# A change to a kernel

A Trainium2 kernel in Tile for eight cores. Each change is traced through the code before it is run; then its result is given, and at the end why.

## The inputs

From the reference program:

~~~python
D_MODEL = 1024
BATCH = 1
SEQ = 1024
DEPTH = 1
HEAD_DIM = 64
DIFF_HEADS = 4
DIFF_WIDTH = DIFF_HEADS * 2 * HEAD_DIM
NSA_HEADS = 8
NSA_KV_HEADS = 2
NSA_GROUP = NSA_HEADS // NSA_KV_HEADS
NSA_WIDTH = NSA_HEADS * HEAD_DIM
NSA_KV_WIDTH = NSA_KV_HEADS * HEAD_DIM
CMP_BLOCK = 32
CMP_STRIDE = 16
CMP_HIDDEN = 128
SEL_BLOCK = 64
SEL_TOPN = 16
WINDOW = 512
N_GATES = 3 * NSA_HEADS
Q_BLOCK = 128
SEL_Q_BLOCK = 32
MIX_WIDTH = DIFF_WIDTH + NSA_WIDTH
D_FF = -(-8 * D_MODEL // (3 * 256)) * 256
N_ALIBI = DIFF_HEADS + NSA_HEADS
LN_EPS = 1e-5
RMS_EPS = 1e-5
NEG_INF = -1e30
DEEPNORM_ALPHA = (2.0 * DEPTH) ** 0.25
DEEPNORM_BETA = (8.0 * DEPTH) ** -0.25
OFF_DQ = 0
OFF_DK = OFF_DQ + DIFF_WIDTH
OFF_DV = OFF_DK + DIFF_WIDTH
OFF_NQ = OFF_DV + DIFF_WIDTH
OFF_CK = OFF_NQ + NSA_WIDTH
OFF_CV = OFF_CK + NSA_KV_WIDTH
OFF_SK = OFF_CV + NSA_KV_WIDTH
OFF_SV = OFF_SK + NSA_KV_WIDTH
OFF_WK = OFF_SV + NSA_KV_WIDTH
OFF_WV = OFF_WK + NSA_KV_WIDTH
N_IN = OFF_G + N_GATES
~~~

The reference program's inputs, by name, type and shape, before any split over the cores:

~~~text
x: bfloat16 [1, 1024, 1024]
w_in: bfloat16 [1, 1024, 2840]
diff_lq1: bfloat16 [1, 64]
diff_lk1: bfloat16 [1, 64]
diff_lq2: bfloat16 [1, 64]
diff_lk2: bfloat16 [1, 64]
diff_subln_g: bfloat16 [1, 128]
cmp_pe_k: bfloat16 [1, 32, 64]
cmp_w1_k: bfloat16 [1, 2048, 128]
cmp_w2_k: bfloat16 [1, 128, 64]
cmp_pe_v: bfloat16 [1, 32, 64]
cmp_w1_v: bfloat16 [1, 2048, 128]
cmp_w2_v: bfloat16 [1, 128, 64]
w_out: bfloat16 [1, 1024, 1024]
ln1_g: bfloat16 [1, 1024]
ln1_b: bfloat16 [1, 1024]
w_gate: bfloat16 [1, 1024, 2816]
w_up: bfloat16 [1, 1024, 2816]
w_down: bfloat16 [1, 2816, 1024]
ln2_g: bfloat16 [1, 1024]
ln2_b: bfloat16 [1, 1024]
~~~

## The kernel

This version passes the check below. Parts that the changes do not touch are left out, as marked.

~~~python
import contextlib
import numpy as np
import ml_dtypes
import concourse.bass as bass
from concourse import mybir
from concourse.replica_groups import get_cc_xor_peer_info
F32 = mybir.dt.float32
BF = mybir.dt.bfloat16
ACT = mybir.ActivationFunctionType
ALU = mybir.AluOpType
GROUPS = [list(range(8))]
ALPHA = 2.0 ** 0.25
NEG = float(np.float32(ml_dtypes.bfloat16(-1e30)))
# ... lines 14 to 17 left out
    return {}
def _split3(a):
    a = a.astype(np.float64)
    out = []
    for _ in range(3):
        t = a.astype(ml_dtypes.bfloat16)
        out.append(t)
        a = a - t.astype(np.float64)
    return np.stack(out)
def _tables():
    slopes = (2.0 ** (-8.0 * (np.arange(12) + 1) / 12)).astype(np.float32).astype(np.float64)
    aux = np.ones((8, 2, 12, 1024), ml_dtypes.bfloat16)
    pos = np.arange(1024)
    for c in range(8):
        for k, sl in enumerate((slopes[c // 2], slopes[4 + c])):
            aux[c, k, 0:3] = _split3(-8 * sl * pos)
            aux[c, k, 9:12] = _split3(8 * sl * pos)
    n = np.arange(63)
    p, f = np.arange(128)[:, None], np.arange(128)[None, :]
    tri_a = np.where(f > p, NEG, 0.0)
    tri_c = np.where(f <= p, NEG, 0.0)
    eye = np.eye(128)
    cm = np.concatenate([eye, tri_a, tri_c], 1).astype(ml_dtypes.bfloat16)
    mc = np.where((16 * n + 31)[None, :] <= pos[:, None], 0.0, NEG)
    mc = mc.reshape(8, 128, 63).transpose(1, 0, 2).reshape(128, 504)
    ah = float(ml_dtypes.bfloat16(ALPHA))
    cm2 = np.concatenate([eye * ah, eye * (ALPHA - ah), mc], 1).astype(ml_dtypes.bfloat16)
    n = np.arange(64)
    mcT = np.where((16 * n + 31 + (n == 63) * 9999)[:, None] <= pos[None, :], 0.0, -1e30).astype(ml_dtypes.bfloat16)
    return aux, cm, cm2, mcT
def kernel(tc, ins, outs):
    nc = tc.nc
    out = outs[0]
    PE, V, S, G, SP = nc.tensor, nc.vector, nc.scalar, nc.gpsimd, nc.sync
    aux_np, cm_np, cm2_np, mcT_np = _tables()
    aux_d = nc.inline_tensor(aux_np, name="tab_aux")
# ... lines 54 to 57 left out
    pid = nc.sync.partition_id()
    pid_v = nc.vector.partition_id()
    pid_g = nc.gpsimd.partition_id()
    with contextlib.ExitStack() as es:
        cst = es.enter_context(tc.sbuf_pool(name="cst", bufs=1))
        p1s = contextlib.ExitStack()
        wk = p1s.enter_context(tc.sbuf_pool(name="a1", bufs=1))
        psA = contextlib.ExitStack()
        ps = psA.enter_context(tc.psum_pool(name="ps", bufs=1))
        phase = [0]
        def big():
            if phase[0]:
                return ps.tile([128, 512], F32, name="s", tag="s", bufs=4)
            return ps.tile([128, 1024], F32, name="big", tag="big", bufs=3)
        def sm(shape, dt=F32, tag="o"):
            return ps.tile(shape, dt, name=tag, tag=tag, bufs=1)
        def after(a, b, cls=mybir.DependencyClass.NoSync):
            tc.add_manual_dep(a.ins, b.ins.name, mybir.DependencyInfo(cls, mybir.DependencyReason.DATA), reason="queue order")
            return a
        chunks = [(c, min(512, DFF - c)) for c in range(0, DFF, 512)]
        wgu = [cst.tile([128, 2, 8, 512], BF, name="wgu%d" % i, tag="wgu%d" % i) for i in range(4)]
        w_o = cst.tile([128, 8, 1024], BF, name="w_o")
        cm = cst.tile([128, 384], BF, name="cm")
        ident, triA, triC = [cm[:, 128 * k:128 * k + 128] for k in range(3)]
# ... lines 82 to 89 left out
        lncf = cst.tile([128, 2, 8], F32, name="lncf")
        mhalf = cst.tile([128, 8], F32, name="mhalf")
        snd_d = cst.tile([128, 8, 128], BF, name="snd_d")
        rcv_d = cst.tile([128, 8, 128], BF, name="rcv_d")
        snd_n = cst.tile([128, 8, 64], BF, name="snd_n")
        rcv_n = cst.tile([128, 8, 64], BF, name="rcv_n")
        xT = wk.tile([128, 8, 1024], BF, name="xT", tag="xT", bufs=1)
        wA = wk.tile([128, 8, 128], BF, name="wA")
        wB = wk.tile([128, 8, 128], BF, name="wB")
        wV = wk.tile([128, 8, 164], BF, name="wV")
        xs = [wk.tile([128, 4608], BF, name="x_sb", tag="PT%d" % b, bufs=1)[:, 0:4096].rearrange("p (b d) -> p b d", b=4) for b in range(2)]
        ksnd = wk.tile([128, 1024], BF, name="ksnd", tag="ksnd", bufs=1)[0:64, :]
# ... lines 102 to 104 left out
        qD, kD = [wk.tile([128, 1024], BF, name=n) for n in ("qD", "kD")]
        dvx = wk.tile([128, 8, 129], BF, name="dvx")
        w1 = wk.tile([128, 2, 16, 128], BF, name="w1")
# ... lines 108 to 111 left out
        mcT = wk.tile([128, 1024], BF, name="mcT")
        qC, qS, qW, kS, kW = [wk.tile([128, 1024], BF, name=n) for n in ("qC", "qS", "qW", "kS", "kW")]
# ... lines 114 to 116 left out
        xr = x[0, :, :].rearrange("(b p) d -> p b d", p=128)
        def ldx(b):
            SP.dma_start(out=xs[b // 4][:, b % 4:b % 4 + 2, :], in_=xr[:, b:b + 2, :])
        def ldw(dst, off, n):
            SP.dma_start(out=dst, in_=w_in[0, :, bass.ds(off, n)].rearrange("(k p) c -> p k c", p=128))
        grp, r, hd = pid // 4, pid % 4, pid // 2
        SP.dma_start(out=cm[:], in_=cm_d[:, :])
        ldx(0)
# ... lines 125 to 133 stand in the diff
        S.activation(dsq[:, 0:1], dsq[:, 3:4], ACT.Exp)
        dyn = wk.tile([128, 16], BF, name="dyn")
        V.memset(dyn[:], 0.0)
        V.tensor_copy(dyn[:, 8:9], dyn[:, bass.ds((pid_v // 4) * 4, 1)])
# ... lines 138 to 149 stand in the diff
        for t in mz:
            G.memset(t[:], 0.0)
        hh = wk.tile([128, 2, 128], BF, name="hh")
        kcT = wk.tile([128, 128], BF, name="kcT")
        vc = wk.tile([128, 65], BF, name="vc")
        mC = wk.tile([128, 8, 128], BF, name="mC")
        G.memset(mC[:], 0.0)
        G.memset(hh[:], 0.0)
        G.memset(kcT[:], 0.0)
        G.memset(kcT[64:65, 0:63], 1.0)
        G.memset(vc[:, 64:65], 0.0)
        G.memset(vc[0:64, 64:65], 1.0)
        G.memset(mhalf[:], -0.5)
        epsc = cst.tile([128, 1], F32, name="epsc")
        G.memset(epsc[:], 1e-5)
        G.memset(dvx[:, :, 128:129], 1.0)
        G.memset(svx[:, :, 64:65], 1.0)
        G.memset(wvx[:, :, 64:65], 1.0)
        for t, k, q in ((qD, 0, 0), (kD, 0, 6), (qS, 1, 0), (kS, 1, 6), (kW, 1, 6), (qW, 1, 0)):
            SP.dma_start(out=t[65:71, :], in_=aux_d[bass.ds(pid, 1), k, q:q + 6, :].rearrange("a r c -> (a r) c"))
        ldw(wV[:, :, 0:128], hd * 128 + OFF_DV, 128)
        ldw(wV[:, :, 128:160], grp * 64 + (r % 2) * 32 + (r // 2) * 256 + OFF_SV, 32)
        ldw(wV[:, :, 160:163], pid * 3 + OFF_G, 3)
        def ldcmp(k, nm):
            SP.dma_start(out=w2[:, 64 * k:64 * k + 64], in_=ins["cmp_w2_" + nm][0, :, :])
            SP.dma_start(out=pe[16 * k:16 * k + 16, :], in_=ins["cmp_pe_" + nm][0, :, :].rearrange("(c a) d -> c (a d)", a=2))
        ldcmp(0, "k")
        ldcmp(1, "v")
        SP.dma_start(out=cm2[:], in_=cm2_d[:, :])
        SP.dma_start(out=mcT[0:64, :], in_=mcT_d[:, :])
        SP.dma_start(out=xo[:], in_=x[0, bass.ds(pid * 128, 128), :])
        for k, nm in enumerate(("diff_lq1", "diff_lk1", "diff_lq2", "diff_lk2")):
            SP.dma_start(out=lqs[:, k, :], in_=ins[nm][0:1, :].to_broadcast([128, 64]))
        SP.dma_start(out=lnc[:, 0, :], in_=ins["ln1_g"][0, :].rearrange("(k p) -> p k", p=128))
        SP.dma_start(out=lnc[:, 1, :], in_=ins["ln1_b"][0, :].rearrange("(k p) -> p k", p=128))
        SP.dma_start(out=subg[:], in_=ins["diff_subln_g"][0, :].rearrange("(p a) -> p a", a=1))
        wor = ins["w_out"][0, :, :].rearrange("(k p) c -> p k c", p=128)
        wr = [ins[nm][0, :, :].rearrange("(k p) c -> p k c", p=128) for nm in ("w_gate", "w_up")]
        def gu(ci):
            c, n = chunks[ci]
            return [(wgu[ci][:, a, k:k + 4, 0:n], wr[a][:, k:k + 4, c:c + n]) for k in (0, 4) for a in range(2)]
        def first(ap):
            return ap[0:1, 0, 0:1]
        pieces = [(w1[:, k, :, :], ins["cmp_w1_" + nm][0, :, :].rearrange("(c p) h -> p c h", p=128)) for k, nm in enumerate(("k", "v"))]
        pieces += [(w_o[:, k:k + 2, :], wor[:, k:k + 2, :]) for k in range(0, 8, 2)]
        for ci in range(4):
            pieces += gu(ci)
# ... lines 197 to 217 stand in the diff
                for k in range(8):
                    PE.matmul(pt[:, b - b0, :], lhsT=xT[:, k, b * 128:(b + 1) * 128], rhs=wV[:, k, 0:163], start=(k == 0), stop=(k == 7))
            m = b1 - b0
            V.tensor_copy(vsnd[:, b0:b1, :], pt[:, 0:m, 128:160])
            V.tensor_copy(dvx[:, b0:b1, 0:128], pt[:, 0:m, 0:128])
            V.tensor_copy(gt[:, b0:b1, :], pt[:, 0:m, 160:163])
        def keep(ap, pattern, cm, op):
            pin(G.affine_select(out=ap, in_=ap, pattern=pattern, compare_op=op, fill=0.0, base=0, channel_multiplier=cm))
        lastp = [None]
        def pin(op):
            if lastp[0] is not None:
                after(op, lastp[0])
            lastp[0] = op
            return op
        def ring():
            Task.nring += 1
            b = (Task.nring - 1) % 6 * 1024
            return PTN[:, b:b + 1024]
        class Task:
            cnt = nring = 0
# ... lines 238 to 243 stand in the diff
            def p1(s):
                i, n = s.i, s.n
# ... lines 246 to 258 stand in the diff
            def pm(s):
                mp = sm([128, 128], tag="mp")
                i = s.i
                PE.matmul(mp[:], lhsT=s.mz[:], rhs=ident, start=True, stop=True)
# ... lines 263 to 280 stand in the diff
            def pv(s, o, vx, dv):
                for j in range(s.lo, s.i + 1):
                    a = (j - s.lo) * 128
                    PE.matmul(o, lhsT=s.PT[:, a:a + 128], rhs=vx[:, j, 0:dv + 1], start=(j == s.lo), stop=(j == s.i))
        class Pair:
            def __init__(s, qT, kT, win):
                s.qT, s.kT = qT, kT
                s.t = [Task(qT, kT, i, win, None) for i in (0, 1)]
            def p1(s):
                sp = big()
                for i, o in ((1, 0), (0, 256)):
# ... lines 292 to 302 stand in the diff
            def pm(s):
                mp = sm([128, 256], tag="mp")
                for i in range(2):
                    PE.matmul(mp[:, i * 128:(i + 1) * 128], lhsT=s.t[i].mz[:], rhs=ident, start=True, stop=True)
                S.copy(s.qT[64:65, 0:256], mp[64:65, :])
# ... lines 308 to 332 stand in the diff
        PTN = wk.tile([128, 6144], BF, name="PTN", tag="xT", bufs=1)
        D, off = [], 0
        for i in range(8):
            D.append(Task(qD, kD, i, False, PTD[:, off:off + (i + 1) * 128]))
            off += (i + 1) * 128
        seq = list(D)
        for i in range(7, 1, -1):
            seq += [Task(qS, kS, i, False, None), Task(qW, kW, i, True, None)]
        seq += [Pair(qS, kS, False), Pair(qW, kW, True)]
        st = {}
        gv = (pid_v // 4) * 4
        gvg = (pid_g // 4) * 4
        def share(dst, k, cut=0, E=V, g=gv):
            E.tensor_copy(dst, kall[:, bass.ds(g + k, 1), cut:1024].rearrange("p a t -> p (a t)"))
# ... lines 347 to 349 left out
        def pvD(i):
            o = sm([128, 2, 129])
            for a in range(2):
                D[i + a].pv(o[:, a, :], dvx, 128)
            rr = rl[:, i:i + 2, 0:1]
            V.reciprocal(rr, o[:, :, 128:129])
            for a in range(2):
                S.activation(snd_d[:, i + a, :], o[:, a, 0:128], ACT.Identity, scale=rl[:, i + a, 0:1])
        def pvN(i0):
            o = sm([128, 2, 2, 65]) if i0 else big()[:, 0:260].rearrange("p (a b c) -> p a b c", a=2, b=2)
            for a in (1, 0):
                i = i0 + a
                L, W = (seq[22 - 2 * i], seq[23 - 2 * i]) if i > 1 else (seq[20].t[i], seq[21].t[i])
                L.pv(o[:, a, 0, :], svx, 64)
                W.pv(o[:, a, 1, :], wvx, 64)
            rr = rl[:, i0:i0 + 2, 1:3]
            rec = V.reciprocal(rr, o[:, :, :, 64])
            if i0 == 0:
                after(rec, st["odn_i"])
            V.tensor_tensor(out=rr, in0=rr, in1=gt[:, i0:i0 + 2, 1:3], op=ALU.mult)
            if i0 > 2:
                V.tensor_tensor(out=accN[:, i0:i0 + 2], in0=o[:, :, :, 0:64], in1=rr.rearrange("p a (b c) -> p a b c", c=1).to_broadcast([128, 2, 2, 64]), op=ALU.mult)
                V.tensor_tensor(out=accN[:, i0:i0 + 2, 0, :], in0=accN[:, i0:i0 + 2, 0, :], in1=accN[:, i0:i0 + 2, 1, :], op=ALU.add)
                return
            for b in range(2):
                for a in (1, 0):
                    st["snd"] = V.scalar_tensor_tensor(out=(accN[:, i0 + a, 0, :], snd_n[:, i0 + a, :])[b], in0=o[:, a, b, 0:64], scalar=rl[:, i0 + a, 1 + b:2 + b],
                                                       in1=(acc[:, i0 + a, :], accN[:, i0 + a, 0, :])[b], op0=ALU.mult, op1=ALU.add)
        def cmp_1():
            peT = wk.tile([128, 32], BF, name="peT")
            ptp = sm([128, 32], BF)
# ... lines 381 to 398 stand in the diff
            V.tensor_tensor(out=h2[:], in0=hx[:], in1=hx[:], op=ALU.mult)
            V.tensor_scalar(h2[:], h2[:], 0.044715, 1.0, op0=ALU.mult, op1=ALU.add)
            V.tensor_tensor(out=h2[:], in0=h2[:], in1=hx[:], op=ALU.mult)
            st["hx"], st["h2"] = hx, h2
        def cmp_3():
            S.activation(st["h2"][:], st["h2"][:], ACT.Tanh, scale=float(np.sqrt(2.0 / np.pi)))
        def cmp_4():
            hx, h2 = st["hx"], st["h2"]
            V.tensor_scalar(h2[:], h2[:], 1.0, 0.5, op0=ALU.add, op1=ALU.mult)
            V.tensor_tensor(out=hh[:, :, 0:63], in0=h2[:], in1=hx[:], op=ALU.mult)
        def cmp_5():
            kp = sm([128, 2, 64])
            PE.matmul(kp[:, 0, 0:63], lhsT=w2[:], rhs=hh[:, 0, 0:63], start=True, stop=True)
            PE.matmul(kp[:, 1, :], lhsT=hh[:, 1, :], rhs=w2[:, 64:128], start=True, stop=True)
            V.tensor_copy(kcT[0:64, 0:63], kp[0:64, 0, 0:63])
            V.tensor_copy(vc[:, 0:64], kp[:, 1, :])
        def cmp_6():
# ... lines 416 to 422 stand in the diff
            PTc = wk.tile([128, 1024], BF, name="PTc")
            V.memset(PTc[:, 0:31], 0.0)
            st["PTc"] = PTc
            for i in range(8):
                PE.matmul(mp[:, i * 128:(i + 1) * 128], lhsT=mC[:, i, :], rhs=ident, start=True, stop=True)
            S.copy(qC[64:65, 0:512], mp[64:65, 0:512])
            V.tensor_copy(qC[64:65, 512:1024], mp[64:65, 512:1024])
        def cmp_8():
# ... lines 431 to 438 stand in the diff
            o = big()[:, 0:260].rearrange("p (a c) -> p a c", a=4)
            for a in range(4):
                PE.matmul(o[:, a, :], lhsT=PTc[:, (i0 + a) * 128:(i0 + a + 1) * 128], rhs=vc[:], start=True, stop=True)
            rr = rl[:, i0:i0 + 4, 3:4]
            V.tensor_scalar(rr, o[:, :, 64:65], 1e-30, None, op0=ALU.max)
            V.reciprocal(rr, rr)
            V.tensor_tensor(out=rr, in0=rr, in1=gt[:, i0:i0 + 4, 0:1], op=ALU.mult)
            V.tensor_tensor(out=acc[:, i0:i0 + 4, :], in0=o[:, :, 0:64], in1=rr.to_broadcast([128, 4, 64]), op=ALU.mult)
        oT = cst.tile([128, 8, 128], BF, name="oT")
        def lamf():
            lscr = wk.tile([128, 64], F32, name="lscr")
            for k in range(2):
                V.scalar_tensor_tensor(out=lscr[:], in0=lqs[:, 2 * k, :], scalar=1.0, in1=lqs[:, 2 * k + 1, :], op0=ALU.mult, op1=ALU.mult, accum_out=lam[:, k:k + 1])
            S.activation(lam[:, 0:2], lam[:, 0:2], ACT.Exp)
            V.tensor_tensor(out=lam[:, 2:3], in0=lam[:, 1:2], in1=lam[:, 0:1], op=ALU.subtract)
            V.tensor_scalar(lam[:, 3:4], lam[:, 2:3], -0.2, None, op0=ALU.add)
            V.tensor_scalar(subgf[:], subg[:], 0.8, None, op0=ALU.mult)
            V.tensor_copy(lncf[:], lnc[:])
        def rms_steps():
            od = wk.tile([128, 4, 128], F32, name="od")
            rd = rcv_d[:].rearrange("p (h c) e -> p h c e", c=2)
            pin(G.tensor_tensor(out=od[:], in0=rd[:, :, 1, :], in1=lam[:, 3:4].rearrange("p (h a) -> p h a", a=1).to_broadcast([128, 4, 128]), op=ALU.mult))
            yield
            pin(G.tensor_tensor(out=od[:], in0=od[:], in1=rd[:, :, 0, :], op=ALU.add))
# ... lines 463 to 484 left out
        def rms_b():
            odn = st["odn"]
            tp = big().bitcast(BF)[:, 0:512].rearrange("p (h t) -> p h t", h=4)
            for h in range(4):
                PE.transpose(tp[:, h, :], odn[:, h, :], ident)
            S.activation(oT[:, 0:4, :], tp, ACT.Identity, scale=subgf[:])
        ccs = contextlib.ExitStack()
        cc = ccs.enter_context(tc.collective(replica_groups=GROUPS, shared_outs=[kall[:], vall[:], rcv_d[:], rcv_n[:]], sems=4))
        i1 = cc.remote_dma_broadcast_einops(kall[:], ksnd, remote_sem=cc.sems[0], repeat="R p f -> S p R f")
        cc.wait_inc(cc.sems[0], i1, acquire=[kall[:]])
        def exchange():
            for k in range(2):
                share(ck2[0:64, k, :], k, 0, G, gvg)
                share(ck2[64:128, k, 0:1023], k, 1, G, gvg)
            i2 = cc.remote_dma_broadcast_einops(vall[:].rearrange("p r b c -> p r (b c)"), vsnd[:].rearrange("p b c -> p (b c)"), remote_sem=cc.sems[1], repeat="R p f -> S p R f")
            cc.wait_inc(cc.sems[1], i2, acquire=[vall[:]])
        def ext_k():
            share(kS[0:64, :], 2)
            share(kW[0:64, :], 3)
        def ext_v():
            for dst, k in ((svx, 0), (wvx, 2)):
                V.tensor_copy(dst[:, :, 0:64].rearrange("p b (a c) -> p b a c", a=2), vall[:, bass.ds(gv + k, 2), :, :].rearrange("p a b c -> p b a c"))
        def a2a(dst, src, k):
            st["inc%d" % k] = cc.remote_dma_broadcast_einops(dst[:], src[:], remote_sem=cc.sems[k], rearrange="R P S F -> S P R F")
        def a2a_w(dst, k):
            cc.wait_inc(cc.sems[k], st["inc%d" % k], acquire=[dst[:]])
        def gates():
            S.activation(gt[:], gt[:], ACT.Exp, scale=-1.0)
            V.tensor_scalar(gt[:], gt[:], 1.0, None, op0=ALU.add)
            V.reciprocal(gt[:], gt[:])
        def addN(i0, E):
# ... lines 516 to 531 stand in the diff
            if 1 <= k:
                seq[k - 1].pm()
                if k != 3 and len(pieces) > 2:
                    feed(seq[k - 1].red)
            if 2 <= k:
                seq[k - 2].p2()
            for f in extra.get(k, ()):
                f()
            rms({14: 1, 15: 1, 16: 1, 17: 2}.get(k, 0))
# ... lines 541 to 549 stand in the diff
            if k < 23:
                seq[k - 1].pm()
                if len(pieces) > 2:
                    feed(seq[k - 1].red)
            for j in {19: (16,), 20: (17,), 21: (18,), 22: (19, 20)}.get(k, ()):
                seq[j].p2()
# ... lines 556 to 566 stand in the diff
        S.activation(dsq[:, 0:1], snd_n[:, 0, 0:1], ACT.Sqrt, scale=0.0, bias=epsc[:])
        last = [None]
        def ld(out, in_):
            d = SP.dma_start(out=out, in_=in_)
            if last[0] is not None:
                after(d, last[0])
            last[0] = d
        for dst, src in pieces:
            ld(dst, src)
            after(last[0], st["snd"], mybir.DependencyClass.Sync)
        p1s.close()
# ... lines 578 to 589 stand in the diff
                PE.matmul(t[:], lhsT=lhsT, rhs=rhs, start=True, stop=True)
        spin(3, ident, snd_n[:].rearrange("p a b -> p (a b)"))
        wgu += [wk.tile([128, 2, 8, n], BF, name="wgu%d" % ci) for ci, n in ((4, 512), (5, 256))]
        w_d = [wk.tile([128, 4, 1024], BF, name="w_d%d" % i) for i in range(6)]
        lnr = wk.tile([128, 4, 1024], BF, name="lnr")
        for dst, src in gu(4):
            ld(dst, src)
        for k, nm in enumerate(("ln1_g", "ln1_b", "ln2_g", "ln2_b")):
            ld(lnr[:, k, :], ins[nm][0:1, :].to_broadcast([128, 1024]))
# ... lines 599 to 601 left out
                ld(w_d[i][:, k % 4:k % 4 + 2, :], wdr[:, k:k + 2, :])
        ldd(0)
        ldd(1)
        for dst, src in gu(5):
            ld(dst, src)
        for i in range(2, 6):
            ldd(i)
        tp = bank("tp", (128, 4, 128), BF)
# ... lines 610 to 620 stand in the diff
            mv = wk.tile([128, 5], F32, name="mv" + name)
            V.bn_aggr(mv[:, 0:2], st[:].rearrange("p a b -> p (a b)"))
            S.activation(mv[:, 2:3], mv[:, 1:2], ACT.Sqrt, bias=epsc[:])
            V.reciprocal(mv[:, 3:4], mv[:, 2:3])
# ... lines 625 to 652 stand in the diff
            for k in range(k0, k1):
                PE.matmul(fo[j][:], lhsT=hT[:, k, :], rhs=w_d[k // 4][:, k % 4, c0:c1], start=(k == 0), stop=(k == 21))
# ... lines 655 to 666 stand in the diff
            if 2 <= ci < 5:
                for j in range(3):
                    down(ci * 4 - 8, ci * 4 - 4, j)
        S.activation(dsq[:, 2:3], sg[:, 0:1], ACT.Sqrt, scale=0.0, bias=epsc[:])
        y2 = [wk.tile([128, 512], F32, name="y2%d" % h) for h in range(2)]
        st2 = wk.tile([128, 4, 6], F32, name="st2")
        def tail(i, j, c0, c1):
            h, o = fcol[j][0] // 512, fcol[j][0]
            y = y2[h][:, (o + c0) % 512:(o + c0) % 512 + c1 - c0]
            V.scalar_tensor_tensor(out=y, in0=xra[:, o + c0:o + c1], scalar=ALPHA, in1=fo[j][:, c0:c1], op0=ALU.mult, op1=ALU.add)
# ... lines 677 to 679 left out
        tail(1, 0, 256, 512)
        for j in (1, 2):
            down(12, 22, j)
            tail(1 + j, j, 0, 256)
        mv2, nmr2 = ln_finish(st2, "2")
        z = [wk.tile([128, 512], BF, name="z%d" % h) for h in range(2)]
        zt = [wk.tile([128, 512], BF, name="zt%d" % h) for h in range(2)]
# ... lines 687 to 698 stand in the diff
                if rank:
                    peer = get_cc_xor_peer_info(arm.logical, rank, node_id_4=arm.node_id_4)
                    for h in range(2):
                        cc.remote_dma(zall[:, rank, h * 512:(h + 1) * 512], z[h][:], remote_sem=cc.sems[h],
                                      pid=peer.peer_pid, routing_id=peer.peer_routing_id, dma_engine_mask=peer.peer_dma_mask)
                else:
                    cc.wait_entry_barrier(synchronizes=[zall[:]])
# ... lines 706 to 710 left out
        for h in range(2):
            sl = slice(h * 512, (h + 1) * 512)
            ld(out[0, 128:1024, sl].rearrange("(r p) f -> p r f", p=128), zall[:, 1:8, sl])
~~~

## The check

Each version is built for the chip and then run in the instruction-level simulator with its race detector on. The run must end, and the outputs must be finite and agree with the reference within bounds. A version can fail by a data race, a semaphore race, a deadlock, NaN or inf, wrong values, a read of memory that it has not written, or a refusal by the build. The simulator fills memory that was never written with NaN and refuses most reads of bytes that still belong to an earlier tile. Tile gives a tile its slot at its first write; tiles of one tag take their slots in the order in which the code first writes them, while other ready work may be reordered; a deadlock over slots is found when the kernel is built.

## Change 1, to the kernel above

~~~diff
--- before.py
+++ after.py
@@ -125,9 +125,9 @@
         ldx(2)
         ldw(wA[:, :, 0:64], pid * 64 + OFF_DQ, 64)
         ldw(wA[:, :, 64:128], pid * 64 + OFF_DK, 64)
-        ldx(4)
         ldw(wB[:, :, 0:64], pid * 64 + OFF_NQ, 64)
         ldw(wB[:, :, 64:128], grp * 64 + r * 128 + (r // 3) * 128 + OFF_CK, 64)
+        ldx(4)
         ldx(6)
         dsq = cst.tile([128, 4], F32, name="dsq")
         V.memset(dsq[:], 1.0)
@@ -138,12 +138,10 @@
         G.tensor_copy(dyn[:, 9:10], dyn[:, bass.ds((pid_g // 4) * 4, 1)])
         wup = wk.tile([128, 512], BF, name="wup")
         V.memset(wup[:], 0.0)
+        mark0 = len(nc.cur_bb.bb.instructions)
         wps = big()
         for k in range(8):
             PE.matmul(wps[:, 0:512], lhsT=wup[:, 0:128], rhs=wup[:], start=True, stop=True)
-        for t in (qD, kD, qS, kS, kW, qC, qW):
-            V.memset(t[64:128, :], 0.0)
-        G.memset(mcT[64:128, :], 0.0)
         for t in (kD, kS, kW):
             G.memset(t[64:65, :], 1.0)
         mz = [wk.tile([128, 128], BF, name="mz%d" % i) for i in range(6)]
@@ -197,21 +195,18 @@
         def feed(m):
             dst, src = pieces.pop(0)
             after(SP.dma_start(out=dst, in_=src), m, mybir.DependencyClass.Sync)
-        def xpose(b, tag, prev=None):
+        def xpose(b, tag, cp):
             pt = sm([128, 8, 128], BF, tag=tag) if tag != "big" else big()[:, 0:512].bitcast(BF).rearrange("p (k t) -> p k t", k=8)
             for k in range(8):
-                t = PE.transpose(pt[:, k, :], xs[b // 4][:, b % 4, k * 128:(k + 1) * 128], ident)
-                if prev is not None:
-                    after(t, prev)
-            cp = V.tensor_copy if b % 2 == 0 else S.copy
+                PE.transpose(pt[:, k, :], xs[b // 4][:, b % 4, k * 128:(k + 1) * 128], ident)
             cp(xT[:, :, b * 128:(b + 1) * 128], pt[:])
-        def projT(w, h, dsts, cp):
+        def projT(w, cuts, dsts, cp):
             pt = big()
-            for k in range(8):
-                mm = PE.matmul(pt[:, 0:512], lhsT=w[:, k, :], rhs=xT[:, k, h * 512:(h + 1) * 512], start=(k == 0), stop=(k == 7))
+            for c0, c1 in zip(cuts, cuts[1:]):
+                for k in range(8):
+                    PE.matmul(pt[:, c0 % 512:c0 % 512 + c1 - c0], lhsT=w[:, k, :], rhs=xT[:, k, c0:c1], start=(k == 0), stop=(k == 7))
             for lo, dst in dsts:
-                cp(dst[0:64, h * 512:(h + 1) * 512], pt[lo:lo + 64, 0:512])
-            return mm
+                cp(dst[0:64, cuts[0]:cuts[-1]], pt[lo:lo + 64, 0:512])
         def projV(b0, b1, tag):
             pt = sm([128, 3, 163], tag=tag)
             for b in range(b0, b1):
@@ -238,6 +233,7 @@
             def __init__(s, qT, kT, i, win, PT):
                 s.__dict__.update(locals())
                 s.ring = PT is None
+                s.pmask = s.ring or i >= 4
                 s.lo = max(0, i - 4) if win else 0
                 s.n = (i - s.lo + 1) * 128
                 s.far = win and i >= 4
@@ -246,13 +242,13 @@
                 s.mz = mz[Task.cnt % 6]
                 s.mcol = s.mz[:, 64:65]
                 Task.cnt += 1
-                q = s.qT[:, i * 128:(i + 1) * 128]
+                q = s.qT[0:71, i * 128:(i + 1) * 128]
                 sp = big()
                 d = n - 128
                 cuts = sorted({0, d, n} | ({128} if s.far else set()) | {c for c in range(0, n, 512)})
                 for c, e in zip(cuts, cuts[1:]):
                     msk = triA if c == d else (triC if s.far and c == 0 else None)
-                    PE.matmul(sp[:, c:e], lhsT=q, rhs=s.kT[:, s.lo * 128 + c:s.lo * 128 + e], start=True, stop=msk is None)
+                    PE.matmul(sp[:, c:e], lhsT=q, rhs=s.kT[0:71, s.lo * 128 + c:s.lo * 128 + e], start=True, stop=msk is None)
                     if msk is not None:
                         PE.matmul(sp[:, c:e], lhsT=ident, rhs=msk, start=False, stop=True)
                 s.red = V.tensor_reduce(out=s.mcol, in_=sp[:, 0:n], axis=mybir.AxisListType.X, op=ALU.max, negate=True)
@@ -263,18 +259,18 @@
                 S.copy(s.qT[64:65, i * 128:(i + 1) * 128], mp[64:65, :])
             def p2(s):
                 i, n = s.i, s.n
-                q = s.qT[:, i * 128:(i + 1) * 128]
+                q = s.qT[0:71, i * 128:(i + 1) * 128]
                 sp = big()
                 for j in range(s.lo, i + 1):
                     o = sp[:, (j - s.lo) * 128:(j - s.lo + 1) * 128]
-                    msk = None if s.ring else triA if j == i else None
-                    PE.matmul(o, lhsT=s.kT[:, j * 128:(j + 1) * 128], rhs=q, start=True, stop=msk is None)
+                    msk = None if s.pmask else triA if j == i else None
+                    PE.matmul(o, lhsT=s.kT[0:71, j * 128:(j + 1) * 128], rhs=q, start=True, stop=msk is None)
                     if msk is not None:
                         PE.matmul(o, lhsT=msk, rhs=ident, start=False, stop=True)
                 if s.ring and s.PT is None:
                     s.PT = ring()
                 S.activation(s.PT[:, 0:n], sp[:, 0:n], ACT.Exp, scale=0.125)
-                if s.ring:
+                if s.pmask:
                     keep(s.PT[:, n - 128:n], [[1, 128]], -1, ALU.is_ge)
                     if s.far:
                         keep(s.PT[:, 0:128], [[-1, 128]], 1, ALU.is_gt)
@@ -292,11 +288,11 @@
                     t = s.t[i]
                     t.mz = mz[Task.cnt % 6]
                     Task.cnt += 1
-                    q = s.qT[:, i * 128:(i + 1) * 128]
+                    q = s.qT[0:71, i * 128:(i + 1) * 128]
                     d = o + i * 128
                     if i:
-                        PE.matmul(sp[:, o:d], lhsT=q, rhs=s.kT[:, 0:128], start=True, stop=True)
-                    PE.matmul(sp[:, d:d + 128], lhsT=q, rhs=s.kT[:, i * 128:i * 128 + 128], start=True, stop=False)
+                        PE.matmul(sp[:, o:d], lhsT=q, rhs=s.kT[0:71, 0:128], start=True, stop=True)
+                    PE.matmul(sp[:, d:d + 128], lhsT=q, rhs=s.kT[0:71, i * 128:i * 128 + 128], start=True, stop=False)
                     PE.matmul(sp[:, d:d + 128], lhsT=ident, rhs=triA, start=False, stop=True)
                 for i, o in ((1, 0), (0, 256)):
                     s.red = V.tensor_reduce(out=s.t[i].mz[:, 64:65], in_=sp[:, o:o + 128 + i * 128], axis=mybir.AxisListType.X, op=ALU.max, negate=True)
@@ -308,25 +304,30 @@
             def p2(s):
                 sp = big()
                 for n, (i, j) in enumerate(((1, 0), (1, 1), (0, 0))):
-                    PE.matmul(sp[:, n * 128:(n + 1) * 128], lhsT=s.kT[:, j * 128:(j + 1) * 128], rhs=s.qT[:, i * 128:(i + 1) * 128], start=True, stop=True)
+                    PE.matmul(sp[:, n * 128:(n + 1) * 128], lhsT=s.kT[0:71, j * 128:(j + 1) * 128], rhs=s.qT[0:71, i * 128:(i + 1) * 128], start=True, stop=True)
                 PT = ring()
                 S.activation(PT[:, 0:384], sp[:, 0:384], ACT.Exp, scale=0.125)
                 keep(PT[:, 128:384].rearrange("p (a f) -> p a f", a=2), [[0, 2], [1, 128]], -1, ALU.is_ge)
                 s.t[1].PT, s.t[0].PT = PT[:, 0:256], PT[:, 256:384]
+        def pin_pe(mark):
+            mms = [i for i in list(nc.cur_bb.bb.instructions)[mark:] if i.engine == mybir.EngineType.PE]
+            for a, b in zip(mms, mms[1:]):
+                tc.add_manual_dep(b, a.name, mybir.DependencyInfo(mybir.DependencyClass.NoSync, mybir.DependencyReason.DATA), reason="queue order")
         evB = [(64, ksnd), (0, qS)]
         evA = [(0, qD), (64, kD)]
-        xpose(0, "o")
-        xpose(1, "mp")
-        xpose(2, "big")
-        xpose(3, "big")
-        m0 = projT(wA, 0, evA, S.copy)
-        xpose(4, "o", m0)
-        xpose(5, "mp", m0)
-        m1 = projT(wB, 0, evB, V.tensor_copy)
-        xpose(6, "o", m1)
-        xpose(7, "mp", m1)
-        projT(wB, 1, evB, V.tensor_copy)
-        projT(wA, 1, evA, S.copy)
+        xpose(0, "o", V.tensor_copy)
+        xpose(1, "mp", S.copy)
+        xpose(2, "big", V.tensor_copy)
+        xpose(3, "big", V.tensor_copy)
+        projT(wA, (0, 256, 512), evA, S.copy)
+        projT(wB, (0, 512), evB, S.copy)
+        xpose(4, "o", V.tensor_copy)
+        xpose(5, "mp", V.tensor_copy)
+        xpose(6, "big", S.copy)
+        xpose(7, "o", V.tensor_copy)
+        projT(wB, (512, 768, 1024), evB, V.tensor_copy)
+        projT(wA, (512, 1024), evA, S.copy)
+        pin_pe(mark0)
         for t in (qW, qC):
             V.tensor_copy(t[0:64, :], qS[0:64, :])
         PTD = wk.tile([128, 4608], BF, name="PTD", tag="PT0", bufs=1)
@@ -381,18 +382,20 @@
             PE.transpose(ptp[:], pe[:], ident[0:32, 0:32])
             V.tensor_copy(peT[:], ptp[:])
             st["peT"] = peT
-        def cmp_2():
-            peT = st["peT"]
-            hp = sm([128, 2, 64])
-            for kv in range(2):
+        def cmp_2(kv):
+                peT = st["peT"]
+                if kv == 0:
+                    st["hs"] = wk.tile([128, 2, 64], F32, name="hs")
+                hp = sm([128, 64])
                 cview = ck2[:, kv, :].rearrange("p (n l) -> p l n", l=16)
                 for c in range(16):
                     l = 2 * c
-                    PE.matmul(hp[:, kv, 0:63], lhsT=w1[:, kv, c, :], rhs=cview[:, l % 16, l // 16:l // 16 + 63], start=(c == 0), stop=(c == 15))
+                    PE.matmul(hp[:, 0:63], lhsT=w1[:, kv, c, :], rhs=cview[:, l % 16, l // 16:l // 16 + 63], start=(c == 0), stop=(c == 15))
                 for c in range(16):
-                    PE.matmul(hp[:, kv, 63:64], lhsT=w1[:, kv, c, :], rhs=peT[:, 16 * kv + c:16 * kv + c + 1], start=(c == 0), stop=(c == 15))
-            hs = wk.tile([128, 2, 64], F32, name="hs")
-            V.tensor_copy(hs[:], hp[:])
+                    PE.matmul(hp[:, 63:64], lhsT=w1[:, kv, c, :], rhs=peT[:, 16 * kv + c:16 * kv + c + 1], start=(c == 0), stop=(c == 15))
+                V.tensor_copy(st["hs"][:, kv, :], hp[:])
+        def cmp_2b():
+            hs = st["hs"]
             hx = wk.tile([128, 2, 63], F32, name="hx")
             V.tensor_tensor(out=hx[:], in0=hs[:, :, 0:63], in1=hs[:, :, 63:64].to_broadcast([128, 2, 63]), op=ALU.add)
             h2 = wk.tile([128, 2, 63], F32, name="h2")
@@ -416,7 +419,7 @@
             sp = sm([128, 8, 64])
             for i in range(8):
                 PE.matmul(sp[:, i, 0:63], lhsT=ident, rhs=mc[:, i, :], start=True, stop=False)
-                PE.matmul(sp[:, i, 0:63], lhsT=qC[:, i * 128:(i + 1) * 128], rhs=kcT[:, 0:63], start=False, stop=True)
+                PE.matmul(sp[:, i, 0:63], lhsT=qC[0:65, i * 128:(i + 1) * 128], rhs=kcT[0:65, 0:63], start=False, stop=True)
             V.tensor_reduce(out=mC[:, :, 64], in_=sp[:, :, 0:63], axis=mybir.AxisListType.X, op=ALU.max, negate=True)
         def cmp_7():
             mp = big()
@@ -431,8 +434,8 @@
             PTc = st["PTc"]
             sp = big()
             for c in (0, 512):
-                PE.matmul(sp[:, c:c + 512], lhsT=ident, rhs=mcT[:, c:c + 512], start=True, stop=False)
-                PE.matmul(sp[:, c:c + 512], lhsT=kcT[:], rhs=qC[:, c:c + 512], start=False, stop=True)
+                PE.matmul(sp[:, c:c + 512], lhsT=ident[0:64, :], rhs=mcT[0:64, c:c + 512], start=True, stop=False)
+                PE.matmul(sp[:, c:c + 512], lhsT=kcT[0:65, :], rhs=qC[0:65, c:c + 512], start=False, stop=True)
             S.activation(PTc[:, 31:1024], sp[:, 31:1024], ACT.Exp, scale=0.125)
         def cmp_9(i0):
             PTc = st["PTc"]
@@ -516,16 +519,19 @@
             st["snd"] = E.tensor_tensor(out=snd_n[:, i0:i0 + 2, :], in0=accN[:, i0:i0 + 2, 0, :], in1=acc[:, i0:i0 + 2, :], op=ALU.add)
         def mixop(*ops):
             for h, k in ops:
-                sl = slice(h * 512, (h + 1) * 512)
+                if h == 2 and k < 0:
+                    mix.append(sm([128, 256]))
+                sl = slice(*fcol[h])
                 if k < 0:
                     PE.matmul(mix[h][:], lhsT=alh, rhs=xo[:, sl], start=True, stop=False)
                     PE.matmul(mix[h][:], lhsT=all_, rhs=xo[:, sl], start=False, stop=False)
                 else:
                     PE.matmul(mix[h][:], lhsT=oT[:, k, :], rhs=w_o[:, k, sl], start=False, stop=False)
+        fcol = [(0, 512), (512, 768), (768, 1024)]
         mix = []
         extra = {0: [lambda: projV(0, 3, "o")], 1: [lambda: projV(3, 6, "mp")], 2: [lambda: projV(6, 8, "o")], 3: [exchange, gates, cmp_1],
-                 4: [lambda: pvD(0), lamf], 6: [lambda: pvD(2), ext_k], 8: [lambda: pvD(4), ext_v], 9: [cmp_2], 10: [lambda: pvD(6), cmp_3], 11: [lambda: a2a(rcv_d, snd_d, 2), cmp_4], 12: [cmp_5],
-                 13: [cmp_6, lambda: a2a_w(rcv_d, 2)], 15: [lambda: pvN(6), cmp_7], 17: [cmp_8],
+                 4: [lambda: pvD(0), lamf], 6: [lambda: pvD(2), ext_k], 8: [lambda: pvD(4), ext_v], 7: [lambda: cmp_2(0)], 9: [lambda: cmp_2(1), cmp_2b], 10: [lambda: pvD(6), cmp_3], 11: [lambda: a2a(rcv_d, snd_d, 2), cmp_4], 12: [cmp_5],
+                 13: [cmp_6, lambda: a2a_w(rcv_d, 2)], 14: [cmp_7], 15: [lambda: pvN(6)], 16: [cmp_8],
                  }
         for k in range(18):
             seq[k].p1()
@@ -541,9 +547,8 @@
         psA.close()
         ps = es.enter_context(tc.psum_pool(name="psB", bufs=1, reuse_waits="tile"))
         phase[0] = 1
-        mix += [ps.tile([128, 512], F32, name="mx", tag="mx", bufs=2) for h in range(2)]
-        code = nc.cur_bb.bb.instructions
-        mark = len(code)
+        mix += [ps.tile([128, 512 - 256 * h], F32, name="mx", tag="mx", bufs=2) for h in range(2)]
+        mark = len(nc.cur_bb.bb.instructions)
         for k in range(18, 24):
             if k < 22:
                 seq[k].p1()
@@ -556,11 +561,9 @@
             rms({18: 1, 19: 1, 20: 1, 21: 9}.get(k, 0))
             for f in {18: [lambda: cmp_9(0)], 19: [lambda: pvN(4)], 20: [lambda: cmp_9(4), lambda: mixop((0, -1))],
                       21: [lambda: addN(6, V), lambda: addN(4, V), lambda: mixop((1, -1))], 22: [],
-                      23: [lambda: pvN(2), seq[21].p2, rms_b, lambda: pvN(0), lambda: mixop(*[(h, k) for h in range(2) for k in range(4)])]}[k]:
+                      23: [lambda: pvN(2), seq[21].p2, rms_b, lambda: pvN(0), lambda: mixop(*[(h, k) for h in range(2) for k in range(4)]), lambda: mixop(*[(2, k) for k in range(-1, 4)])]}[k]:
                 f()
-        mms = [i for i in list(code)[mark:] if i.engine == mybir.EngineType.PE]
-        for a, b in zip(mms, mms[1:]):
-            tc.add_manual_dep(b, a.name, mybir.DependencyInfo(mybir.DependencyClass.NoSync, mybir.DependencyReason.DATA), reason="queue order")
+        pin_pe(mark)
         a2a(rcv_n, snd_n, 3)
         a2a_w(rcv_n, 3)
         ccs.close()
@@ -578,12 +581,10 @@
         wk = es.enter_context(tc.sbuf_pool(name="a2", bufs=1, reuse_waits="tile"))
         def bank(tag, shape=(128, 512), dt=F32):
             if tag == "tp":
-                bank.n += 1
-                return ps.tile(list(shape), dt, name="tp", tag="mp" if bank.n > 3 else ("o", "mp")[bank.n % 2], bufs=1)
+                return ps.tile(list(shape), dt, name="tp", tag="mp", bufs=1)
             if tag in "gu":
                 tag = "s"
             return ps.tile(list(shape), dt, name=tag, tag=tag, bufs=4 if tag == "s" else 2)
-        bank.n = 0
         def spin(n, lhsT, rhs):
             t = bank("s")
             for k in range(n):
@@ -610,11 +611,10 @@
         for h in range(4):
             PE.transpose(tp[:, h, :], rcv_n[:, 2 * h:2 * h + 2, :].rearrange("p a b -> p (a b)"), ident)
         V.tensor_copy(oT[:, 4:8, :], tp[:])
-        st1 = wk.tile([128, 2, 6], F32, name="st1")
-        for h in range(2):
-            sl = slice(h * 512, (h + 1) * 512)
+        st1 = wk.tile([128, 3, 6], F32, name="st1")
+        for h in range(3):
             for k in range(4, 8):
-                PE.matmul(mix[h][:], lhsT=oT[:, k, :], rhs=w_o[:, k, sl], start=False, stop=(k == 7))
+                PE.matmul(mix[h][:], lhsT=oT[:, k, :], rhs=w_o[:, k, slice(*fcol[h])], start=False, stop=(k == 7))
             V.bn_stats(st1[:, h, :], mix[h][:])
         spin(8, oT[:, 7, :], w_o[:, 7, 0:512])
         def ln_finish(st, name):
@@ -625,28 +625,31 @@
             V.scalar_tensor_tensor(out=mv[:, 4:5], in0=mv[:, 0:1], scalar=-1.0, in1=mv[:, 3:4], op0=ALU.mult, op1=ALU.mult)
             return mv, mv[:, 4:5]
         mv1, nmr1 = ln_finish(st1, "1")
-        xn = [wk.tile([128, 512], BF, name="xn%d" % h) for h in range(2)]
-        x1T = [wk.tile([128, 4, 128], BF, name="x1T%d" % h) for h in range(2)]
-        V.tensor_scalar(xn[0][:], mix[0][:], mv1[:, 0:1], mv1[:, 3:4], op0=ALU.subtract, op1=ALU.mult)
-        S.activation(xn[1][:], mix[1][:], ACT.Identity, bias=nmr1, scale=mv1[:, 3:4])
-        for h in range(2):
-            tp = bank("tp", (128, 4, 128), BF)
-            for k in range(4):
-                PE.transpose(tp[:, k, :], xn[h][:, k * 128:(k + 1) * 128], ident)
-            for k in range(4):
-                kk = 4 * h + k
-                if h == 0:
-                    V.tensor_scalar(x1T[h][:, k, :], tp[:, k, :], lncf[:, 0, kk:kk + 1], lncf[:, 1, kk:kk + 1], op0=ALU.mult, op1=ALU.add)
+        xn = [wk.tile([128, 256], BF, name="xn%d" % q) for q in range(4)]
+        x1T = [wk.tile([128, 2, 128], BF, name="x1T%d" % q) for q in range(4)]
+        mq = [mix[0][:, 0:256], mix[0][:, 256:512], mix[1][:], mix[2][:]]
+        for q in (0, 1):
+            V.tensor_scalar(xn[q][:], mq[q], mv1[:, 0:1], mv1[:, 3:4], op0=ALU.subtract, op1=ALU.mult)
+        for q in (2, 3):
+            S.activation(xn[q][:], mq[q], ACT.Identity, bias=nmr1, scale=mv1[:, 3:4])
+        QO = (0, 2, 1, 3)
+        for q in QO:
+            tp = bank("tp", (128, 2, 128), BF) if q == 0 else bank("s")[:, 0:128].bitcast(BF).rearrange("p (a b) -> p a b", a=2)
+            for k in range(2):
+                PE.transpose(tp[:, k, :], xn[q][:, k * 128:(k + 1) * 128], ident)
+            for k in range(2):
+                kk = 2 * q + k
+                if q < 2:
+                    V.tensor_scalar(x1T[q][:, k, :], tp[:, k, :], lncf[:, 0, kk:kk + 1], lncf[:, 1, kk:kk + 1], op0=ALU.mult, op1=ALU.add)
                 else:
-                    S.activation(x1T[h][:, k, :], tp[:, k, :], ACT.Identity, bias=lncf[:, 1, kk:kk + 1], scale=lncf[:, 0, kk:kk + 1])
-        S.activation(dsq[:, 1:2], x1T[1][:, 3, 0:1], ACT.Silu, scale=0.0)
+                    S.activation(x1T[q][:, k, :], tp[:, k, :], ACT.Identity, bias=lncf[:, 1, kk:kk + 1], scale=lncf[:, 0, kk:kk + 1])
+        S.activation(dsq[:, 1:2], x1T[3][:, 1, 0:1], ACT.Silu, scale=0.0)
         xra = wk.tile([128, 1024], F32, name="xra")
-        for h in range(2):
-            sl = slice(h * 512, (h + 1) * 512)
-            G.tensor_tensor(out=xra[:, sl], in0=xn[h][:], in1=lnr[:, 0, sl], op=ALU.mult)
+        for q in range(4):
+            sl = slice(q * 256, (q + 1) * 256)
+            G.tensor_tensor(out=xra[:, sl], in0=xn[q][:], in1=lnr[:, 0, sl], op=ALU.mult)
             G.tensor_tensor(out=xra[:, sl], in0=xra[:, sl], in1=lnr[:, 1, sl], op=ALU.add)
         fo = [bank("mx"), bank("mx", (128, 256)), ps.tile([128, 256], F32, name="fo2", tag="o", bufs=1)]
-        fcol = [(0, 512), (512, 768), (768, 1024)]
         hT = wk.tile([128, 22, 128], BF, name="hT")
         def down(k0, k1, j):
             c0, c1 = fcol[j]
@@ -655,12 +658,12 @@
         for ci, (c, n) in enumerate(chunks):
             gu = [bank("g"), bank("u")]
             nb = n // 128
-            for h in ((0, 8),) if ci else ((0, 4), (4, 8)):
+            for ks in (range(8),) if ci else [(2 * q, 2 * q + 1) for q in QO]:
                 for a in range(2):
                     for b in range(nb):
                         bs = slice(b * 128, (b + 1) * 128)
-                        for k in range(*h):
-                            PE.matmul(gu[a][:, bs], lhsT=wgu[ci][:, a, k, bs], rhs=x1T[k // 4][:, k % 4, :], start=(k == 0 and (ci > 0 or b == 0)), stop=(k == 7 and (ci > 0 or b == nb - 1)))
+                        for k in ks:
+                            PE.matmul(gu[a][:, bs], lhsT=wgu[ci][:, a, k, bs], rhs=x1T[k // 2][:, k % 2, :], start=(k == 0 and (ci > 0 or b == 0)), stop=(k == 7 and (ci > 0 or b == nb - 1)))
             sg = wk.tile([128, 512], BF, name="sg", tag="sg", bufs=2)
             S.activation(sg[:, 0:n], gu[0][:, 0:n], ACT.Silu)
             V.tensor_tensor(out=hT[:, ci * 4:ci * 4 + nb, :].rearrange("p a b -> p (a b)"), in0=sg[:, 0:n], in1=gu[1][:, 0:n], op=ALU.mult)
@@ -687,12 +690,13 @@
         zu = [wk.tile([128, 512], BF, name="zu%d" % h) for h in range(2)]
         zall = cst.tile([128, 8, 1024], BF, name="zall", tag="wgu0")
         G.memset(zall[:, 1:8, :], 0.0)
+        S.activation(zt[0][:, 256:512], y2[0][:, 256:512], ACT.Identity, bias=nmr2, scale=mv2[:, 3:4])
         S.activation(zt[1][:], y2[1][:], ACT.Identity, bias=nmr2, scale=mv2[:, 3:4])
-        V.tensor_scalar(zt[0][:], y2[0][:], mv2[:, 0:1], mv2[:, 3:4], op0=ALU.subtract, op1=ALU.mult)
+        prev = V.tensor_scalar(zt[0][:, 0:256], y2[0][:, 0:256], mv2[:, 0:1], mv2[:, 3:4], op0=ALU.subtract, op1=ALU.mult)
         for h in range(2):
             sl = slice(h * 512, (h + 1) * 512)
-            V.tensor_tensor(out=zu[h][:], in0=zt[h][:], in1=lnr[:, 2, sl], op=ALU.mult)
-            V.tensor_tensor(out=z[h][:], in0=zu[h][:], in1=lnr[:, 3, sl], op=ALU.add)
+            prev = after(V.tensor_tensor(out=zu[h][:], in0=zt[h][:], in1=lnr[:, 2, sl], op=ALU.mult), prev)
+            prev = after(V.tensor_tensor(out=z[h][:], in0=zu[h][:], in1=lnr[:, 3, sl], op=ALU.add), prev)
         with tc.collective(replica_groups=GROUPS, shared_outs=[zall[:]], sems=2) as cc:
             for arm in tc.SwitchCoreId([mybir.EngineType.Pool]):
                 rank = arm.logical % 8
~~~

### Trace

1. Hunks in order.
 - Loads: `ldx(4)` moves behind the `wB` loads.
 - Warm-up: `mark0` is taken. The memsets of rows 64:128 of `qD, kD, qS, kS, kW, qC, qW` and of `mcT` go.
 - `xpose` and `projT`: new signatures, column cuts, explicit copy engines.
 - `Task` and `Pair`: `pmask`; operands narrowed from 128 rows to `0:71`.
 - `pin_pe` is new, and the projections are reordered over tags `o`, `mp`, `big`.
 - `cmp_2` is split over kv with `hs` in `st`; `cmp_6` and `cmp_8` are narrowed to 65 (and 64) rows.
 - `mixop` gains a third column block in tag `o`; the `extra` slots move.
 - psB: `mix[1]` has 256 columns; `bank("tp")` uses tag `mp` only.
 - `st1` is [128,3,6]; `xn` and `x1T` become four quarters.
 - Gate and up matmuls loop in `QO` order; `zt[0]` is split over S and V, with `prev` edges.

2. Loads. The same bytes go to the same tiles and only SP's program order differs. `xs[1]` is written by `ldx(4)` and `ldx(6)` before block 4 is transposed. Closed.

3. Removed memsets: who now writes rows 64 and up? The q tiles get rows 0:64 from `cp(dst[0:64, cuts[0]:cuts[-1]], ...)` or from `V.tensor_copy(t[0:64, :], qS[0:64, :])`. Rows 65:71 come from `SP.dma_start(out=t[65:71, :], ...)` for `qD, kD, qS, kS, kW, qW`. Row 64 of `kD, kS, kW` comes from `G.memset(t[64:65, :], 1.0)`. Row 64 of `qD, qS, qW` is written in print only by the two `pm`: `S.copy(s.qT[64:65, i * 128:(i + 1) * 128], mp[64:65, :])` in `Task` and, for `qS` and `qW`, `S.copy(s.qT[64:65, 0:256], mp[64:65, :])` in `Pair`.

4. Is row 64 of q read before `pm`? Main loop at k=0: `seq[0].p1()` runs, and `seq[k - 1].pm()` runs only if `1 <= k`. With i=0, `p1` has `q = s.qT[0:71, 0:128]`, n = 128, d = 0, cuts {0,128}. The matmul is `PE.matmul(sp[:, 0:128], lhsT=q, rhs=s.kT[0:71, 0:128], ...)`. The slice 0:71 includes partition 64. The data flow is fixed: `p1` produces `s.red` into `mcol`, the `mp` matmul carries it, and `S.copy` puts it in row 64. So `pm` of task i follows `p1` of task i. Columns 0:128 of row 64 of `qD` are therefore read with no printed write before them.

5. The same for other trips. At k=4 (i=4), columns 512:640 are written by `pm` at k=5, after `p1`. At i=7, columns 896:1024 likewise. No earlier task writes a later block. Tasks on `qS` and `qW` (i = 7 to 2) and the pairs (columns 0:256) have the same order. In the former code the removed `V.memset(t[64:128, :], 0.0)` supplied the zero, so the row contributed 0 × 1.0 to the first pass.

6. Could another tile's write give that row? `evA` sends 64-row blocks into `dst[0:64]` only. The aux DMA starts at 65. `qD` is a tile of its own in `a1`. Lines 108 to 111 and 114 to 116 are left out; no printed line writes this row, and the removed memset supplied it so far.

7. `qC` has the same gap. `cmp_6` multiplies `qC[0:65, ...]` by `kcT[0:65, 0:63]`, and row 64 of `qC` is first written in `cmp_7` by `S.copy(qC[64:65, 0:512], ...)`. `cmp_8` comes later and is served.

8. What the value does: memory never written holds NaN in this simulator. The matmul sums over 71 partitions, and NaN × 1.0 spoils all 128 columns of `sp`. `V.tensor_reduce` with max reads it, its result goes to `mz`, and `pm` copies it into row 64 of `qD`. `p2` then feeds Exp, and `pvD` carries the result to `snd_d`.

9. The other narrowings. Rows 71:128 of q and k are no longer read, so dropping their zeros is harmless. `mcT[0:64, :]` is filled by its DMA and `ident[0:64, :]` matches it in 64 rows. `kcT` is memset whole and row 64 is 1.0 in 0:63.

10. `pmask`: D tasks with i >= 4 lose the triA matmul and gain `keep` on `PT[:, n-128:n]`. `far` is false there, so one `affine_select` on GpSimd in SBUF does the triangle. `pvD` reads after it. Closed.

11. PE order and PSUM tags: `big` is 3 × 2 banks, `o` and `mp` one each, 8 in all. In order: `wps` big, 0 in `o`, 1 in `mp`, 2 and 3 in big, then projT in `wps`'s slot, whose only users are the earlier warm-up matmuls. The next projT takes block 2's slot after its copy, and none of these waits runs backwards through `pin_pe`. The second cut at column 256 starts a new group in the same bank after the first group ended; the Trainium skill on PSUM says `first_mm` clears bits, not data. Closed.

12. `cmp_2(0)` at k=7 follows `cmp_1` and `exchange` at k=3, and `hs` is filled by both halves before `cmp_2b`. Each `hp` group ends before the next starts. Closed.

13. psB: `s` 4, `mx` 2, `o` 1, `mp` 1 make 8 banks. `mix[2]` takes `o` after `pvN(2)`, and `pvN(0)` uses `big()`. `fo[2]` takes `o` only after `xn[2]`, `xn[3]` and the statistics have been read. No circle appears.

14. `bn_stats` now sees 512, 256 and 256 columns; whether `bn_aggr` weighs these by count the Trainium skill does not say. `x1T[k // 2][:, k % 2, :]` covers k = 0..7. In the first chunk `QO` begins with k=0 and ends with k=7, so the start and stop flags fit. In `zt[0]` both halves are written before `zu[0]`. Closed, bar the weighting.

15. Weighing: the build-side places show no cycle or illegal operand. The certain fault on every schedule is the first-pass read of row 64 of `qD`, at k=0, because its writer depends on its result. The bytes belong to the same tile, are not refused as another tile's, and come back as NaN. The forecast is that NaN turns up in the first score tile. The label of an unwritten read is the near alternative; a write in a left-out line is the only way out.

Verdict before the run: it produces NaN or inf (chance of passing: 8 in 100).

### Result

The version read memory that it had not written, or went out of bounds.

~~~text
concourse.bass_interp.WorkerFailure: Worker process crashed during simulation: 1 (exit code 1), 2 (exit code 1), 3 (exit code 1), 4 (exit code 1), 5 (exit code 1), 6 (exit code 1), 7 (exit code 1), 8 (exit code 1)
Worker 1 raised RuntimeError: Attempt to read data for sbuf tensor qD_137 (id: 34) accessed memory that's partially uninitialized
(The other workers' errors are in this exception's `raised`, and on stderr.)
~~~

## Trying a fix

Step 4 found this: the partly unwritten read of `qD_137` is row 64 inside `q = s.qT[0:71, ...]`, read by `p1` before `pm` writes it. Steps 5 and 7 name `qS`, `qW` and `qC`, which need the same zero row, so all four get it.

~~~diff
--- before.py
+++ after.py
@@ -143,4 +143,6 @@
         for k in range(8):
             PE.matmul(wps[:, 0:512], lhsT=wup[:, 0:128], rhs=wup[:], start=True, stop=True)
+        for t in (qD, qS, qC, qW):
+            V.memset(t[64:65, :], 0.0)
         for t in (kD, kS, kW):
             G.memset(t[64:65, :], 1.0)
~~~

Row 64 of the four q tiles becomes zero before any score pass, rows 0:64 and 65:71 keep their writers, and rows from 71 up stay unread. No tile, bank or slot is added, and Tile orders the later `S.copy` writes after the memsets. What the first fault may have hidden is the unequal widths 512, 256 and 256 in `bn_aggr` and the unmasked Exp for `qD` tasks with i of 4 or more, whose triangle `affine_select` fills afterwards. Both look sound, so a pass is likely. Chance of passing: 85 in 100.

The patched version passed the check.

The run confirms that zeros in row 64 let the whole check pass; the patched version was not run on a chip. The patch cures the fault and takes back one row of the removed memsets on four tiles. `G.memset` could write it too. The `qC` hunk was not tested alone. The forecast's "rows 0:64 and 65:71 keep their writers" is false for `qC`: no printed line writes its rows 65:71, and its matmuls read only `0:65`.

## Why change 1 failed

The deciding rule is the check's: a plain matmul's read of never-written SBUF memory is refused. Before the change, `V.memset(t[64:128, :], 0.0)` on the q tiles gave row 64 a value before `p1` and `cmp_6` read it.

The refusal is the simulator's; on a chip (not run), by the code, leftover SBUF bytes times 1.0 would shift each query's scores. A modest shift cancels in the normalisation, but a large one or NaN spoils the exponentials, so harm is possible.

The trace in hindsight. The trace found the unwritten read; its predicted symptom was wrong. Steps 3 to 5 decided it, and they hold.
Step 15 is false where it says that the bytes "come back as NaN" and that NaN turns up in the first score tile. The read itself was refused as uninitialized, so the flow in step 8 never happened.
Step 13 holds, but for two reasons that it does not separate. The slot `o` itself waits only for the readers of `mix[2]`, which are `bn_stats` and `xn[3]`; `mq[2]` is `mix[1]`, in tag `mx`, and `xn[2]` comes earlier because the first write of `fo[2]` needs `hT`, which needs every quarter of `x1T`.
Step 6 left open a writer in omitted lines; the message rules one out for the read it met. Step 7's `qC` gap is real by the printed code, and the patched version closes it with `qC` in the new memset loop, though no run met it. Step 14's unequal widths stay in the patched version, whose outputs agree with the reference within the check's bounds.

To carry over. When a wide memset is removed because operands were narrowed, list the writer of every partition still inside the new slice before its first read, especially a row whose only later writer depends on that read.
